# A change to a kernel

A Trainium2 kernel in raw Bass. Each change is traced through the code before it is run; then its result is given, and at the end why.

## The inputs

From the reference program:

~~~python
D_MODEL = 1024
BATCH = 1
SEQ = 2048
DEPTH = 1
MIX_WIDTH = D_MODEL
ATT_WIDTH = MIX_WIDTH // 2
CONV_WIDTH = MIX_WIDTH - ATT_WIDTH
ATT_HEADS = 4
ATT_DH = ATT_WIDTH // (2 * ATT_HEADS)
ATT_VH = 2 * ATT_DH
CONV_GROUPS = 8
CONV_K = 3
D_FF = ((8 * D_MODEL // 3 + 255) // 256) * 256
N_BUCKETS = 32
MAX_DISTANCE = 128
Q_BLOCK = 128
EPS = 1e-6
IN_WIDTH = 3 * ATT_WIDTH + 3 * CONV_WIDTH
kernel_name = 'hybrid_diffattn_shortconv_encoder'
_drawn_inputs = setup_inputs
def setup_inputs(seed: int = 0) -> dict:
    key = jax.random.key(seed)
    ks = jax.random.split(key, 20)
    f32 = jnp.float32
    nrm = lambda k, shape, scale: jax.random.normal(k, shape, f32) * scale
    return {
        'x': jax.random.normal(ks[0], (BATCH, SEQ, D_MODEL), f32),
        'norm_mix_g': 1.0 + nrm(ks[1], (DEPTH, D_MODEL), 0.02),
        'w_in': nrm(ks[2], (DEPTH, D_MODEL, IN_WIDTH), D_MODEL ** -0.5),
        'lambda_q1': nrm(ks[3], (DEPTH, ATT_DH), 0.1),
        'lambda_k1': nrm(ks[4], (DEPTH, ATT_DH), 0.1),
        'lambda_q2': nrm(ks[5], (DEPTH, ATT_DH), 0.1),
        'lambda_k2': nrm(ks[6], (DEPTH, ATT_DH), 0.1),
        'subln_g': 1.0 + nrm(ks[7], (DEPTH, ATT_VH), 0.02),
        'rel_bias': nrm(ks[8], (N_BUCKETS, ATT_HEADS), 0.5),
        'conv_w': nrm(ks[9], (DEPTH, CONV_K, CONV_WIDTH), CONV_K ** -0.5),
        'w_out': nrm(ks[10], (DEPTH, MIX_WIDTH, D_MODEL), MIX_WIDTH ** -0.5),
        'norm_ffn_g': 1.0 + nrm(ks[11], (DEPTH, D_MODEL), 0.02),
        'w_gate': nrm(ks[12], (DEPTH, D_MODEL, D_FF), D_MODEL ** -0.5),
        'w_up': nrm(ks[13], (DEPTH, D_MODEL, D_FF), D_MODEL ** -0.5),
        'w_down': nrm(ks[14], (DEPTH, D_FF, D_MODEL), D_FF ** -0.5),
        'final_g': 1.0 + nrm(ks[15], (D_MODEL,), 0.02),
    }
def setup_inputs(seed=0):
    import zlib
    import numpy as np
    out = dict(_drawn_inputs(seed))
    spreads = {}
    factors = {'lambda_q1': 4.691,
     'lambda_k1': 3.414,
     'lambda_q2': 8.0,
     'subln_g': 5.848,
     'norm_ffn_g': 4.87,
     'final_g': 2.859}
    for name, (base, spread) in spreads.items():
        noise = np.random.default_rng([zlib.crc32(name.encode()), seed]).standard_normal(out[name].shape)
        drawn = base * np.exp(spread * noise) if base else spread * noise
        out[name] = __import__('jax').numpy.asarray(drawn.astype(out[name].dtype))
    for name, factor in factors.items():
        out[name] = (out[name] * factor).astype(out[name].dtype)
    return out
~~~

## The kernel

This version passes the check below. Parts that the changes do not touch are left out, as marked.

~~~python
from contextlib import ExitStack
import concourse.bass as bass
from concourse import mybir
from concourse.alu_op_type import AluOpType as ALU
FP32 = mybir.dt.float32
F32R = mybir.dt.float32r
ACT = mybir.ActivationFunctionType
AXIS = mybir.AxisListType
P = 128
BANK = 512
SEQ, D = 2048, 1024
HEADS, DH = 4, 64
# ... lines 13 to 15 left out
KT = D // P
# ... lines 17 to 28 left out
def build(nc, x, norm_mix_g, w_in, lambda_q1, lambda_k1, lambda_q2, lambda_k2, subln_g, rel_bias, conv_w,
# ... lines 30 to 38 left out
    with ExitStack() as kept:
        def sem(name):
            return kept.enter_context(nc.semaphore(name))
# ... lines 42 to 50 left out
        def placed(offset, name, shape, dt=FP32):
# ... lines 52 to 72 left out
        projected = front.enter_context(nc.psum_tensor("projected", [P, 4 * BANK], FP32))
        u_turned = front.enter_context(nc.psum_tensor("u_turned", [P, 2, KT, P], FP32))
# ... lines 75 to 101 left out
        v_part = [placed(131072 + 8192 * n, f"v_part_{'hi' if n == 0 else 'lo'}", [P, KEY_TILES, P], F32R) for n in range(2)]
        o_t = placed(147456, "o_t", [P, BANK])
        o_sq = placed(149504, "o_sq", [P, BANK])
        q_part = [placed(159744 - 8192 * n, f"q_part_{'hi' if n == 0 else 'lo'}", [P, 2, 2, BANK], F32R) for n in range(2)]
# ... lines 106 to 119 left out
        scores = mid.enter_context(nc.psum_tensor("scores", [P, 2, HALF], FP32))
        tile_turned = mid.enter_context(nc.psum_tensor("tile_turned", [P, 2, 4, P], FP32))
        o_sum = mid.enter_context(nc.psum_tensor("o_sum", [P, BANK], FP32))
        o_norm = mid.enter_context(nc.psum_tensor("o_norm", [P, BANK], FP32))
        mid.close()
        k_loaded, near_loaded, att_stored = map(sem, ("k_loaded", "near_loaded", "att_stored"))
        q_loaded = [sem(f"q_loaded_{i}") for i in range(2)]
# ... lines 127 to 132 stand in the diff
        group_turned, group_hi = sem("group_turned"), sem("group_hi")
        group_lo = sem("group_lo")
        o_ready, o_sq_ready, o_mean_ready, head_mean_ready, head_rstd_ready, spread_ready, att_ready = map(
            sem, ("o_ready", "o_sq_ready", "o_mean_ready", "head_mean_ready", "head_rstd_ready", "spread_ready", "att_ready"))
        def exists(h, t, ahead=0):
            return not isinstance(h, int) or 0 <= 16 * h + t + ahead < 16 * HEADS
# ... lines 139 to 145 left out
        def groups_before(h, t):
            if isinstance(h, int):
                return sum(len(step_groups(0, n)) for n in range(16 * h + t))
            return 68 * h + groups_before(0, t)
        def turned_bank(h, t, index):
            return tile_turned[:, (groups_before(0, 16 * h + t if isinstance(h, int) else t) + index) % 2]
# ... lines 152 to 155 left out
        def weight_scale(triple, r):
            return DH ** -0.5 if isinstance(triple, int) and 3 * triple + r < HEADS else 1.0
        PROLOGUE, LATER = range(0, 8), range(8, 24)
# ... lines 159 to 169 left out
                     "b0 r b1 g0 b2 g1 b3 g2",
                     "a b0 r g0 b1 g1 g2 b2 b3 g3 g4")
        back_psum = ExitStack()
# ... lines 173 to 216 stand in the diff
        z_turned = [banks[:, 4 + 2 * n:6 + 2 * n].rearrange("p b (k q) -> p (b k) q", q=P) for n in range(2)]
        c_bank = [banks[:, b] for b in (0, 1, 4, 5)]
        BANK_OF = (0, 1, 0, 2, 3, 2, 3)
        y_banks = [banks[:, b:b + 2].rearrange("p b n -> p (b n)") for b in (2, 6, 0, 4)]
        rows_dram = nc.dram_tensor("rows_x", (SEQ, D), FP32, kind="Internal").ap()
        z_dram = nc.dram_tensor("z_blocks", (2, 7, 4, P, BANK), FP32, kind="Internal").ap()
        hid_dram = nc.dram_tensor("hidden_t", (F_CHUNKS, P, SEQ), FP32, kind="Internal").ap()
# ... lines 224 to 230 stand in the diff
        rows_stored = [sem(f"rows_stored_{i}") for i in range(2)]
        ffn_gain_loaded, out_gain_loaded = sem("ffn_gain_loaded"), sem("out_gain_loaded")
        o_hi_ready, o_lo_ready, m_hi_ready, m_lo_ready = map(sem, ("o_hi_ready", "o_lo_ready", "m_hi_ready", "m_lo_ready"))
# ... lines 234 to 254 left out
        def _(sp):
# ... lines 256 to 258 left out
            def load_x(sb, j):
                sp.wait_ge(u_ready, 4 * sb + j + 1)
                rows = x_rows[sb * BANK + j * P:sb * BANK + (j + 1) * P, :] if isinstance(sb, int) else x_rows[bass.ds(sb * BANK + j * P, P), :]
                sp.dma_start(x_tile[:, j % 2], rows).then_inc(x_loaded[j % 2], 16)
# ... lines 263 to 278 left out
            def store_first(sb, r):
                sp.wait_ge(piece_staged, 3 + 3 * sb + r + 1)
                rows = slice(sb * BANK, (sb + 1) * BANK) if isinstance(sb, int) else bass.ds(sb * BANK, BANK)
# ... lines 282 to 345 left out
            sp.wait_ge(bias_stored, 16 * HEADS)
# ... lines 347 to 352 left out
            def attention_step(h, t):
                tt = t % 16
                head = h + t // 16
                if t in K_LOAD_STEPS and exists(h, 16):
                    if t == K_LOAD_STEPS[0]:
                        sp.wait_ge(scores_ready, 64 * h + 4 * t)
                    load_k(h + 1, K_LOAD_STEPS.index(t))
                if tt in (2, 3) and exists(h, t):
                    sp.wait_ge(group_turned, groups_before(h, t + 1))
                    load_v(head, tt)
                if t in (8, 9) and exists(h, 16):
                    sp.wait_ge(group_turned, groups_before(h, t - 2))
                    load_v(h + 1, t - 8)
                if t == 10 and exists(h, 16):
                    sp.wait_ge(window_ready, 3 * h + 2)
                    load_near(h + 1)
                if t % 4 == 3 and exists(h, t, -11):
                    sp.wait_ge(att_ready, 4 * h + t // 4 - 2 + 1)
                    back = t // 4 - 2
                    sp.dma_start(att_dram[bass.ds(P * h + P * (back // 4), P), (back % 4) * BANK:(back % 4 + 1) * BANK],
                                 att_out[:, :]).then_inc(att_stored, 16)
                if t % 4 == 3 and exists(h, t, 5):
                    sp.wait_ge(scores_ready, 64 * h + 4 * t + 4)
                    load_q((h, t // 4 + 2))
            for t in PROLOGUE:
                attention_step(0, t)
# ... lines 379 to 392 stand in the diff
            def load_rows(n):
                i = ORDER[n]
                if n >= 2:
                    sp.wait_ge(rows_stored[n % 2], 16 * (n // 2))
                    sp.wait_ge(z_ready, n - 1)
                sp.dma_start(rows[:, n % 2], x_rows[i * P:(i + 1) * P, :]).then_inc(rows_loaded[n % 2], 16)
            def store_rows(n):
                i = ORDER[n]
                sp.wait_ge(rows_added, n + 1)
                sp.dma_start(rows_dram[i * P:(i + 1) * P, :], rows[:, n % 2]).then_inc(rows_stored[n % 2], 16)
            def store_z(pair):
                half, column = pair // 4, pair % 4 * P
                sp.wait_ge(zt_ready, 2 * pair + 2)
                for k, src in ((0, zt[:, 0, 0:4]), (2, zt[:, 0, 4:8]), (6, zt[:, 1, 4:8])):
                    sp.dma_start(z_dram[half, k, :, :, column:column + P].rearrange("k p t -> p k t"), src).then_inc(z_stored[half], 16)
# ... lines 408 to 421 stand in the diff
                                 ).then_inc(gu_loaded[slot], 16)
            for n in range(N_ROWS):
                if n % 2 == 0 and n + 2 < N_ROWS:
                    load_m(n + 2)
                    load_m(n + 3)
                if n == 2:
                    load_gate_up(0, 0)
                if n % 2 == 0 and n >= 2:
                    store_z(n // 2 - 1)
                if n == N_ROWS - 1:
                    sp.wait_ge(o_summed, N_ROWS)
                    for k in (4, 5, 6):
                        sp.dma_start(z_slot[k][1][:, :, :].bitcast(FP32), z_dram[0, k].rearrange("k p t -> p k t")).then_inc(z_placed[k - 4], 16)
                store_rows(n)
                if n + 2 < N_ROWS:
                    load_rows(n + 2)
                if n in (10, 11, 12, 13):
# ... lines 439 to 442 left out
                    sp.dma_start(z_stage[0][:, :, :], z_dram[0, n - 10].rearrange("k p t -> p k t")).then_inc(z_loaded[0], 16)
            def store_hid(half, step, chunk, b):
                sp.wait_ge(hid_ready, 2 + 2 * step + b + 1)
                sp.dma_start(hid_dram[bass.ds(chunk, 1), :, half * HALF + b * BANK:half * HALF + (b + 1) * BANK].rearrange("o p t -> p (o t)"),
                             hid_stage[:, b]).then_inc(hid_stored[b], 16)
            def load_z_next(k):
                sp.wait_ge(z_lo_ready, 7 + k - 2)
                sp.wait_ge(z_stored[1], 16 * 28)
                sp.wait_ge(rows_stored[k % 2], 16 * (N_ROWS // 2))
                sp.dma_start(z_stage[k % 3][:, :, :], z_dram[1, k].rearrange("k p t -> p k t")).then_inc(z_loaded[k % 3], 16)
# ... lines 453 to 458 left out
            sp.wait_ge(z_ready, N_ROWS)
            sp.wait_ge(z_turned_ready, N_ROWS)
# ... lines 461 to 519 left out
        def _(pool):
# ... lines 521 to 530 left out
            def attention_step(h, t):
                if exists(h, t, -1):
                    n, tt, slot_0, slot_1 = 16 * h + t - 1, (t - 1) % 16, (t - 1) % 4, (t - 1) % 2
                    pool.wait_ge(exp_ready, 2 * n + 1)
                    nc.gpsimd.tensor_tensor(ratio[:, slot_1:slot_1 + 1], exp_sum[:, 0, tt:tt + 1], neg_lambda[:, :], ALU.mult).then_inc(ratio_ready, 1)
                    nc.gpsimd.tensor_tensor(sum_0_sq[:, tt:tt + 1], exp_sum[:, 0, tt:tt + 1], exp_sum[:, 0, tt:tt + 1], ALU.mult)
                    pool.wait_ge(ratio_ready, n + 1)
                    pool.wait_ge(recip_ready, n + 1)
                    nc.gpsimd.tensor_scalar(exp_1[:, slot_1], exp_1[:, slot_1], recip_1[:, slot_1:slot_1 + 1], ratio[:, slot_1:slot_1 + 1],
                                            ALU.mult, ALU.mult).then_inc(scaled, 1)
                    pool.wait_ge(scaled, n + 1)
                    nc.gpsimd.tensor_tensor(exp_0[:, slot_0], exp_0[:, slot_0], exp_1[:, slot_1], ALU.add).then_inc(mixed_ready, 1)
                if t % 4 == 1 and exists(h, t, -9):
                    pool.wait_ge(head_mean_ready, 4 * h + t // 4 - 1)
                    nc.gpsimd.tensor_tensor(head_rstd[:, :], head_mean[:, :], neg_half[:, :], ALU.pow).then_inc(head_rstd_ready, 1)
            for t in PROLOGUE:
                attention_step(0, t)
# ... lines 548 to 556 stand in the diff
            for n in range(N_ROWS):
                rsqrt_row(n)
            for group in range(4):
                for j in range(4):
                    n = 4 * group + j
                    pool.wait_ge(y_mean_ready, n + 1)
                    nc.gpsimd.tensor_tensor(y_rstd[:, n:n + 1], y_mean[:, n:n + 1], neg_half[:, 0:1], ALU.pow).then_inc(y_rstd_ready, 1)
                for j in range(4):
                    n = 4 * group + j
                    pool.wait_ge(out_ready, n + 1)
                    pool.dma_start(out[0, n * P:(n + 1) * P, :], y_rows[:, n % 8]).then_inc(out_stored[n % 8], 16)
        @block.scalar
        def _(act):
            for i in range(4):
                act.sem_inc(stored[i], 16)
            def split_weights(triple, r):
                act.wait_ge(w_loaded[r], 16 * triple + 16)
                nc.scalar.activation(w_part[0][:, r], w_raw[:, r], ACT.Copy, scale=weight_scale(triple, r)).then_inc(w_hi_ready, 1)
            def square(sb, j):
# ... lines 576 to 578 left out
                nc.scalar.activation(conv_y[:, 0:D], x_tile[:, j % 2], ACT.Square,
                                     accum_out=sumsq[:, j:j + 1]).then_inc(sumsq_ready, 1)
            def split_u(sb, j):
# ... lines 582 to 584 left out
                else:
                    nc.scalar.activation(wait_col[:, j % 2:j % 2 + 1], identity[:, 0:1], ACT.Copy)
                    at = bass.ds(sb * BANK + j * P, P)
                nc.scalar.activation(u_t[0][:, :, at], u_turned[:, j % 2], ACT.Copy).then_inc(u_hi_ready, 1)
# ... lines 589 to 658 left out
            def exponential(h, t, part):
                rows = exp_0[:, t % 4] if part == 0 else exp_1[:, t % 2]
# ... lines 661 to 663 left out
            def split_group(h, t, index):
# ... lines 665 to 670 left out
                nc.scalar.activation(dst, turned_bank(h, t, index), ACT.Copy).then_inc(group_hi, 1)
            def attention_step(h, t):
                tt, head = t % 16, h + t // 16
                if tt == 0 and t and exists(h, t):
                    act.wait_ge(bias_added, 2 + 64 * h + 4 * t)
                    fill_near(head)
                if tt == 1 and t > 1 and exists(h, t):
                    fill_far(head, 0)
                groups = len(step_groups(h, t))
                for what in ACT_ORDER[t % 4].split():
                    if what == "x1" and exists(h, t, -1):
                        exponential(h, t - 1, 1)
                    if what == "x0" and exists(h, t):
                        exponential(h, t, 0)
                    if what[0] == "g" and int(what[1]) < groups:
                        split_group(h, t, int(what[1]))
                    if what == "o" and exists(h, t, -8):
                        act.wait_ge(o_ready, 4 * h + t // 4 - 1)
                        if not exists(h, t):
                            act.wait_ge(att_ready, 4 * h + t // 4 - 2)
                        nc.scalar.activation(o_t[:, :], o_sum[:, :], ACT.Copy)
                        nc.scalar.activation(o_sq[:, :], o_sum[:, :], ACT.Square).then_inc(o_sq_ready, 1)
                for index in range(ACT_ORDER[t % 4].count("g"), groups):
                    split_group(h, t, index)
                if t == 15 and exists(h, 16):
                    act.wait_ge(bias_added, 2 + 64 * h + 4 * 14)
                    fill_far(h + 1, 1)
# ... lines 698 to 702 left out
            for t in PROLOGUE:
                attention_step(0, t)
# ... lines 705 to 714 stand in the diff
                    act.wait_ge(o_summed, n - 1)
# ... lines 716 to 722 stand in the diff
                    act.wait_ge(z_turned_ready, n)
                nc.scalar.activation(z_tile[:, :], rows[:, n % 2], ACT.Square, accum_out=row_sumsq[:, n:n + 1]).then_inc(row_sumsq_ready, 1)
            def evacuate_z(n):
                act.wait_ge(z_turned_ready, n + 1)
                pair = n // 2
                if pair and n % 2 == 0:
                    act.wait_ge(z_stored[(pair - 1) // 4], 16 * 7 * ((pair - 1) % 4 + 1))
                nc.scalar.activation(zt[:, n % 2], z_turned[n % 2], ACT.Copy).then_inc(zt_ready, 1)
            def split_z(half, k, stage, loads):
# ... lines 732 to 734 left out
                nc.scalar.activation(z_slot[k][0][:, :, :], z_stage[stage][:, :, :], ACT.Copy).then_inc(z_hi_ready, 1)
            def split_placed_z(k):
                act.wait_ge(z_placed[k - 4], 16)
                nc.scalar.activation(z_slot[k][0][:, :, :], z_slot[k][1][:, :, :].bitcast(FP32), ACT.Copy).then_inc(z_hi_ready, 1)
            def split_w(step, slot, k, first=False):
                if not first:
                    act.wait_ge(product_ready, 7 * step - 7 + k + 1)
                src, n_sum = ((g_raw[slot][:, 0:4], 0), (w_sum[:, 1], 2), (g_raw[slot][:, 4:8], 0), (w_sum[:, 2], 3), (w_sum[:, 0], 1),
                              (up_raw[slot][:, 4:8], 0), (w_sum[:, 3], 4))[k]
                act.wait_ge(gu_loaded[slot], 16 * (step - slot) + 32)
                if n_sum:
                    act.wait_ge(w_sum_ready, 4 * step + n_sum)
                nc.scalar.activation(w_slot[k][0][:, :, :], src, ACT.Copy).then_inc(w_hi_ready_2, 1)
            def copy_p_0(step):
                act.wait_ge(product_ready, 7 * step + 1)
                nc.scalar.activation(p_0[:, :], c_bank[0], ACT.Copy).then_inc(p_0_ready, 1)
            def silu_first(step):
                act.wait_ge(product_ready, 7 * step + 3)
                act.wait_ge(hid_ready, 2 * step - 1 + 2)
                nc.scalar.activation(silu_0[:, :], c_bank[0], ACT.Silu).then_inc(silu_0_ready, 1)
            def silu_second(step):
                act.wait_ge(combined, 5 * step + C12 + 5)
                nc.scalar.activation(u_2[:, :], u_2[:, :], ACT.Silu).then_inc(silu_1_ready, 1)
            def gate_up_step(step, slot, later=None):
                copy_p_0(step)
                for k in range(7):
                    if k == 2:
                        silu_first(step)
                    split_w(step + 1, 1 - slot, k)
# ... lines 764 to 772 stand in the diff
                if n + 2 < N_ROWS:
                    split_m(n + 2)
                if n >= 1:
                    evacuate_z(n - 1)
                if n == 6:
                    for k in range(3):
                        split_w(0, 0, k, True)
                if n in (11, 12, 13):
                    split_z(0, n - 11, 0, n - 10)
            act.wait_ge(o_summed, N_ROWS)
# ... lines 783 to 791 stand in the diff
            split_w(1, 1, 1)
            split_placed_z(6)
            act.wait_ge(z_stored[1], 16 * 28)
            silu_first(0)
            for k in range(2, 7):
                split_w(1, 1, k)
# ... lines 798 to 806 left out
            def split_down(group, chunk, slot, parts_used=True):
# ... lines 808 to 811 left out
                nc.scalar.activation(hid_part[slot][0][:, :], hid_raw[:, slot], ACT.Copy).then_inc(f_hi_ready, 1)
                act.wait_ge(down_loaded[slot], 8 * F_CHUNKS * group + 8 * (chunk - slot) + 16)
                nc.scalar.activation(down_part[slot][0][:, :], down_raw[:, slot], ACT.Copy).then_inc(f_hi_ready, 1)
            def square_y(group, j):
                n = 4 * group + j
                act.wait_ge(y_added, n + 1)
                nc.scalar.activation(sink[:, j], y_rows[:, n % 8], ACT.Square, accum_out=y_sumsq[:, n:n + 1]).then_inc(y_sumsq_ready, 1)
# ... lines 819 to 836 left out
        def _(dve):
# ... lines 838 to 975 left out
            def add_bias(h, t, unit):
                part, half = divmod(unit, 2)
                rows = exp_0[:, t % 4] if part == 0 else exp_1[:, t % 2]
# ... lines 979 to 987 left out
            def split_group(h, t, index):
# ... lines 989 to 993 left out
                dve.wait_ge(group_hi, groups_before(h, t) + index + 1)
                nc.vector.tensor_tensor(parts[1][at], turned_bank(h, t, index), parts[0][at].bitcast(FP32), ALU.subtract).then_inc(group_lo, 1)
            def attention_step(h, t):
                tt = t % 16
                if exists(h, t):
                    if tt == 0:
                        dve.wait_ge(window_ready, 3 * (h + t // 16) + 2)
                    if tt == 2:
                        dve.wait_ge(window_ready, 3 * (h + t // 16) + 3)
                groups = len(step_groups(h, t))
                for what in DVE_ORDER[t % 4].split():
                    if what[0] == "b" and exists(h, t):
                        add_bias(h, t, int(what[1]))
                    if what[0] == "g" and int(what[1]) < groups:
                        split_group(h, t, int(what[1]))
                    if what == "r" and exists(h, t, -1):
                        tb, slot = (t - 1) % 16, (t - 1) % 2
                        dve.wait_ge(exp_ready, 32 * h + 2 * t)
                        nc.vector.reciprocal(recip_1[:, slot:slot + 1], exp_sum[:, 1, tb:tb + 1]).then_inc(recip_ready, 1)
                    if what == "h" and exists(h, t, -9):
                        back = (t // 4 - 2) % 4
                        dve.wait_ge(o_mean_ready, 4 * h + t // 4 - 1)
                        nc.vector.scalar_tensor_tensor(head_mean[:, :], sum_0_sq[:, 4 * back:4 * back + 4], EPS, o_norm[:, 0:4],
                                                       ALU.mult, ALU.add).then_inc(head_mean_ready, 1)
                    if what == "a" and exists(h, t, -11):
                        dve.wait_ge(spread_ready, 4 * h + t // 4 - 1)
                        dve.wait_ge(att_stored, 64 * h + 16 * (t // 4 - 2) + 16)
                        nc.vector.scalar_tensor_tensor(att_out[:, :], o_t[:, :], subln_col[:, :], o_norm[:, :],
                                                       ALU.mult, ALU.mult).then_inc(att_ready, 1)
                for index in range(DVE_ORDER[t % 4].count("g"), groups):
                    split_group(h, t, index)
            dve.wait_ge(piece_ready, 12 * QKV_TRIPLES + 12 * CONV_GROUPS)
            dve.wait_ge(conv_evacuated, 4 + 12 * CONV_GROUPS)
            nc.vector.memset(mean_col[:, :], 1.0 / P)
            for t in PROLOGUE:
                attention_step(0, t)
# ... lines 1030 to 1050 stand in the diff
                dve.wait_ge(rows_loaded[n % 2], 16 * (n // 2) + 16)
                nc.vector.tensor_tensor(rows[:, n % 2], o_sums[n % 2], rows[:, n % 2], ALU.add).then_inc(rows_added, 1)
            def norm_rows(n):
                dve.wait_ge(row_sumsq_ready, n + 1)
                nc.vector.tensor_scalar(row_mean[:, n:n + 1], row_sumsq[:, n:n + 1], 1.0 / D, EPS, ALU.mult, ALU.add).then_inc(row_mean_ready, 1)
                dve.wait_ge(row_rstd_ready, n + 1)
                nc.vector.scalar_tensor_tensor(z_tile[:, :], rows[:, n % 2], row_rstd[:, n:n + 1], ffn_gain[:, :],
                                               ALU.mult, ALU.mult).then_inc(z_ready, 1)
            def split_z(half, k, stage):
                dve.wait_ge(z_hi_ready, 7 * half + k + 1)
                nc.vector.tensor_tensor(z_slot[k][1][:, :, :], z_stage[stage][:, :, :], z_slot[k][0][:, :, :].bitcast(FP32),
                                        ALU.subtract).then_inc(z_lo_ready, 1)
            def split_placed_z(k):
                dve.wait_ge(z_hi_ready, k + 1)
                raw = z_slot[k][1][:, :, :]
                nc.vector.tensor_tensor(raw, raw.bitcast(FP32), z_slot[k][0][:, :, :].bitcast(FP32), ALU.subtract).then_inc(z_lo_ready, 1)
            def sum_z(pair):
# ... lines 1068 to 1070 left out
                b11, b21, b12, b22 = zt[:, 0, 0:4], zt[:, 0, 4:8], zt[:, 1, 0:4], zt[:, 1, 4:8]
                t1, t2, t3, t4 = (zt_sum[:, n] for n in range(4))
# ... lines 1073 to 1091 left out
            def split_w(step, slot, k):
                src = (g_raw[slot][:, 0:4], w_sum[:, 1], g_raw[slot][:, 4:8], w_sum[:, 2], w_sum[:, 0], up_raw[slot][:, 4:8], w_sum[:, 3])[k]
                dve.wait_ge(w_hi_ready_2, 7 * step + k + 1)
                nc.vector.tensor_tensor(w_slot[k][1][:, :, :], src, w_slot[k][0][:, :, :].bitcast(FP32), ALU.subtract).then_inc(w_lo_ready_2, 1)
# ... lines 1096 to 1111 left out
            def hidden(step, b):
# ... lines 1113 to 1118 left out
                nc.vector.tensor_tensor(hid_stage[:, b], (up_0, up_1)[b][:, :], (silu_0, u_2)[b][:, :], ALU.mult).then_inc(hid_ready, 1)
            def gate_up_step(step, slot, later=None, next_sums=True):
                for k in range(7):
# ... lines 1122 to 1132 left out
                    split_w(step + 1, 1 - slot, k)
                    if k == 1:
                        sum_weights(step + 1, 1 - slot, 1)
                    if later:
                        later(k)
# ... lines 1138 to 1149 stand in the diff
                    dve.wait_ge(ffn_gain_loaded, 16)
                norm_rows(n)
                if n % 2 == 0 and n >= 2:
# ... lines 1153 to 1156 left out
                if n == 6:
                    for k in range(3):
                        split_w(0, 0, k)
# ... lines 1160 to 1162 left out
            split_w(0, 0, 3)
            make_u_2(0)
            for k in range(4, 7):
                split_w(0, 0, k)
            split_placed_z(4)
            sum_z(N_ROWS // 2 - 1)
# ... lines 1169 to 1171 left out
            split_w(1, 1, 0)
# ... lines 1173 to 1246 left out
        def _(pe):
# ... lines 1248 to 1253 left out
            def product(bank, r, rows):
                for kt in range(KT):
                    for n, (w, u) in enumerate(((0, 0), (0, 1), (1, 0))):
                        last = nc.tensor.matmul(projected[:, bank * BANK:(bank + 1) * BANK], w_part[w][:, r, kt],
# ... lines 1258 to 1260 left out
            def turn_u(sb, j):
                pe.wait_ge(u_ready, 2 + 4 * sb + j + 1)
                pe.wait_ge(u_lo_ready, 4 * sb + j + 1)
                for kt in range(KT):
                    last = nc.tensor.transpose(u_turned[:, j % 2, kt], u_tile[:, j % 2, kt * P:(kt + 1) * P],
# ... lines 1266 to 1300 left out
            def score_unit(h, t, unit):
                part, half = divmod(unit, 2)
                pe.wait_ge(bias_added, 64 * h + 4 * t + unit + 1)
                for n in range(2):
                    for b in range(2):
                        last = nc.tensor.matmul(scores[:, unit % 2, b * BANK:(b + 1) * BANK],
# ... lines 1307 to 1309 left out
                last.then_inc(scores_ready, 1)
            def turn_group(h, t, index):
# ... lines 1312 to 1314 left out
                if q == 0 and tile is not None:
                    pe.wait_ge(mixed_ready, 16 * h + tile + 1)
                pe.wait_ge(group_lo, groups_before(h, t) + index + 1)
                for i in range(4):
# ... lines 1319 to 1322 left out
                    last = nc.tensor.transpose(turned_bank(h, t, index)[:, i], src, identity[:, :])
                last.then_inc(group_turned, 1)
            def value_part(h, t, e):
                for kt in range(2 * e, 2 * e + 2):
                    for n, (v, a) in enumerate(((0, 0), (0, 1), (1, 0))):
                        last = nc.tensor.matmul(o_sum[:, :], v_part[v][:, kt], a_t[a][:, kt],
# ... lines 1329 to 1334 stand in the diff
                    if n == 0 and tile % 4 == 0:
                        pe.wait_ge(q_loaded[tile // 4 % 2], 64 * (2 * h + tile // 8 + 1))
# ... lines 1337 to 1339 left out
            def attention_step(h, t):
                groups = len(step_groups(h, t))
                for what in PE_ORDER[t % 4].split():
                    n = int(what[1:] or 0)
                    if what[0] in "sS":
                        units(h, t, int(what[0] == "S"), n)
                    if what[0] == "g" and n < groups:
                        turn_group(h, t, n)
                    if what[0] == "e" and exists(h, t, -4 - t % 4):
                        if t % 4 == 1 and n % 2 == 0:
                            pe.wait_ge(group_lo, 2 + groups_before(h, t) + n // 2 + 1)
                        if t % 4 == 2:
                            pe.wait_ge(group_lo, 2 + groups_before(h, t))
                        value_part(h, t, n)
                    if what == "M" and exists(h, t, -8):
                        pe.wait_ge(o_sq_ready, 4 * h + t // 4 - 1)
                        for j in range(4):
                            last = nc.tensor.matmul(o_norm[:, j:j + 1], o_sq[:, j * P:(j + 1) * P], mean_col[:, :], start=True, stop=True)
                        last.then_inc(o_mean_ready, 1)
                    if what == "R" and exists(h, t, -10):
                        pe.wait_ge(head_rstd_ready, 4 * h + t // 4 - 1)
                        for j in range(4):
                            last = nc.tensor.matmul(o_norm[:, j * P:(j + 1) * P], head_rstd[:, j:j + 1].to_broadcast([P, P]), identity[:, :],
                                                    start=True, stop=True)
                        last.then_inc(spread_ready, 1)
                for index in range(PE_ORDER[t % 4].count("g"), groups):
                    turn_group(h, t, index)
# ... lines 1367 to 1371 left out
            for t in PROLOGUE:
                attention_step(0, t)
# ... lines 1374 to 1382 stand in the diff
                pe.wait_ge(m_lo_ready, n + 1)
                for kt in range(KT):
                    if n == 0:
                        pe.wait_ge(o_lo_ready, kt + 1)
# ... lines 1387 to 1393 stand in the diff
                pe.wait_ge(z_ready, n + 1)
                if n >= 2:
                    pe.wait_ge(zt_ready, n - 1)
                for kt in range(KT):
                    last = nc.tensor.transpose(z_turned[n % 2][:, kt], z_tile[:, kt * P:(kt + 1) * P], identity[:, :])
                last.then_inc(z_turned_ready, 1)
            def block_product(step, k, fresh=None):
# ... lines 1401 to 1417 left out
                for kt in range(4):
                    for t, (w, z) in enumerate(((0, 0), (0, 1), (1, 0))):
                        last = nc.tensor.matmul(c_bank[BANK_OF[k]], w_slot[k][w][:, kt], z_slot[k][z][:, kt],
                                                start=(kt == 0 and t == 0 and k in (0, 1, 3, 4)), stop=(kt == 3 and t == 2),
                                                skip_group_check=True)
                last.then_inc(product_ready, 1)
            def first_product(k):
# ... lines 1425 to 1432 left out
                for kt in range(4):
                    for t, (w, z) in enumerate(((0, 0), (0, 1), (1, 0))):
                        last = nc.tensor.matmul(c_bank[BANK_OF[k]], w_slot[k][w][:, kt], z_slot[k][z][:, kt],
                                                start=(kt == 0 and t == 0 and k in (0, 1, 3, 4)), stop=(kt == 3 and t == 2),
                                                skip_group_check=True)
# ... lines 1438 to 1443 stand in the diff
            first_product(0)
            first_product(1)
            turn_z(N_ROWS - 1)
            first_product(2)
            pe.wait_ge(zt_ready, N_ROWS - 1)
# ... lines 1449 to 1458 left out
            def down_chunk(group, chunk, slot, fresh=False, final=False):
                n = F_CHUNKS * group + chunk
                pe.wait_ge(f_lo_ready, 2 * n + 2)
                for j in range(4):
# ... lines 1463 to 1466 left out
                    for t, (h, w) in enumerate(((0, 0), (0, 1), (1, 0))):
                        for c in range(2):
                            last = nc.tensor.matmul(y_banks[j][:, c * BANK:(c + 1) * BANK], hid_part[slot][h][:, j * P:(j + 1) * P],
                                                    down_part[slot][w][:, c * BANK:(c + 1) * BANK], start=(fresh and t == 0),
                                                    stop=(final and t == 2))
                    last.then_inc(y_ready, 1)
# ... lines 1473 to 1506 left out
~~~

## The check

Each version is built for the chip and then run in the instruction-level simulator with its race detector on. The run must end, and the outputs must be finite and agree with the reference within bounds. A version can fail by a data race, a semaphore race, a deadlock, NaN or inf, wrong values, a read of memory that it has not written, or a refusal by the build. The simulator fills memory that was never written with NaN and refuses most reads of bytes that still belong to an earlier tile.

## Change 1, to the kernel above

~~~diff
--- before.py
+++ after.py
@@ -127,6 +127,7 @@
         v_loaded = [sem(f"v_loaded_{i}") for i in range(2)]
         window_ready = sem("window_ready")
         scores_ready = sem("scores_ready")
+        first_values_done = sem("first_values_done")
         bias_added = sem("bias_added")
         exp_ready, recip_ready, ratio_ready, scaled, mixed_ready = map(
             sem, ("exp_ready", "recip_ready", "ratio_ready", "scaled", "mixed_ready"))
@@ -173,44 +174,44 @@
         origin = (nc.sbuf_base + 63) // 64 * 64
         def at(offset, name, shape, dt=FP32):
             return nc.alloc_sbuf_tensor_at(name, shape, dt, offset=origin + offset)
-        SLOT = 16384
-        tail = 7 * SLOT
-        z_slot = [[at(SLOT * k + 8192 * n, f"z_{'hi' if n == 0 else 'lo'}_{k}", [P, 4, BANK], F32R) for n in range(2)] for k in range(7)]
-        o_part = [at(3 * SLOT + 32768 * n, f"o_part_{'hi' if n == 0 else 'lo'}", [P, KT, D], F32R) for n in range(2)]
+        z_slot = [[at(start + 8192 * n, f"z_{'hi' if n == 0 else 'lo'}_{k}", [P, 4, BANK], F32R) for n in range(2)]
+                  for k, start in enumerate((0, 16384, 49152, 151552, 177664, 98304, 114688))]
+        o_part = [[at(start + 4096 * n, f"o_part_{'hi' if n == 0 else 'lo'}_{kt}", [P, D], F32R)
+                   for kt, start in enumerate((151552, 159744, 167936, 177664, 185856, 196096, 98304, 106496))] for n in range(2)]
         o_raw = at(0, "o_raw", [P, KT, D])
-        m_part = [at(tail + 8192 * n, f"m_part_{'hi' if n == 0 else 'lo'}", [P, 2, KT, P], F32R) for n in range(2)]
-        m_raw = at(tail + 16384, "m_raw", [P, 2, KT, P])
-        ffn_gain = at(tail + 24576, "ffn_gain", [P, D])
-        rows = at(tail + 28672, "rows", [P, 2, D])
-        z_tile = at(tail + 36864, "z_tile", [P, D])
-        zt = at(tail + 40960, "zt", [P, 2, KT, P])
-        zt_sum = at(tail + 49152, "zt_sum", [P, 4, 4, P])
-        w_at = [81920 + 4096 * k for k in range(3)] + [4096 * k for k in range(4)]
-        w_slot = [[at(tail + w_at[k] + 2048 * n, f"w_{'hi' if n == 0 else 'lo'}_{k}", [P, 4, P], F32R) for n in range(2)] for k in range(7)]
-        z_stage = [at(tail + offset, f"z_stage_{i}", [P, 4, BANK]) for i, offset in enumerate((73728, 28672, 49152))]
-        p_0 = at(tail + 16384, "p_0", [P, BANK])
-        u_2 = at(tail + 18432, "u_2", [P, BANK])
-        u_3 = at(tail + 20480, "u_3", [P, BANK])
-        up_1 = at(tail + 22528, "up_1", [P, BANK])
-        up_0 = at(tail + 40960, "up_0", [P, BANK])
-        silu_0 = at(tail + 43008, "silu_0", [P, BANK])
-        hid_stage = at(tail + 45056, "hid_stage", [P, 2, BANK])
-        g_raw = [at(tail + 57344, "gate_raw_0", [P, KT, P]), at(tail + 24576, "gate_raw_1", [P, KT, P])]
-        up_raw = [at(tail + 61440, "up_raw_0", [P, KT, P]), at(tail + 36864, "up_raw_1", [P, KT, P])]
-        w_sum = at(tail + 65536, "w_sum", [P, 4, 4, P])
-        down_raw = at(tail + 49152, "down_raw", [P, 2, D])
-        hid_raw = at(tail + 28672, "hid_raw", [P, 2, BANK])
-        hid_part = [[at(SLOT * s + 2048 * n, f"hid_{'hi' if n == 0 else 'lo'}_{s}", [P, BANK], F32R) for n in range(2)] for s in range(2)]
-        down_part = [[at(SLOT * s + 4096 + 4096 * n, f"down_{'hi' if n == 0 else 'lo'}_{s}", [P, D], F32R) for n in range(2)] for s in range(2)]
-        y_rows = at(2 * SLOT, "y_rows", [P, 8, D])
-        out_gain = at(4 * SLOT, "out_gain", [P, D])
-        sink = at(5 * SLOT, "sink", [P, 4, D])
-        row_sumsq = at(tail + 94208, "row_sumsq", [P, 16])
-        row_mean = at(tail + 94272, "row_mean", [P, 16])
-        row_rstd = at(tail + 94336, "row_rstd", [P, 16])
-        y_sumsq = at(tail + 94400, "y_sumsq", [P, 16])
-        y_mean = at(tail + 94464, "y_mean", [P, 16])
-        y_rstd = at(tail + 94528, "y_rstd", [P, 16])
+        m_part = [at(114688 + 8192 * n, f"m_part_{'hi' if n == 0 else 'lo'}", [P, 2, KT, P], F32R) for n in range(2)]
+        m_raw = at(32768, "m_raw", [P, 2, KT, P])
+        rows = at(40960, "rows", [P, 2, D])
+        zt = at(65536, "zt", [P, 2, KT, P])
+        zt_sum = at(73728, "zt_sum", [P, 4, 4, P])
+        ffn_gain = at(139264, "ffn_gain", [P, D])
+        z_tile = at(143360, "z_tile", [P, D])
+        w_at = ((147456, 149504), (204288, 206336), (208384, 194048), (167936, 169984), (172032, 174080), (40960, 43008), (45056, 47104))
+        w_slot = [[at(w_at[k][n], f"w_{'hi' if n == 0 else 'lo'}_{k}", [P, 4, P], F32R) for n in range(2)] for k in range(7)]
+        z_stage = [at(offset, f"z_stage_{i}", [P, 4, BANK]) for i, offset in enumerate((131072, 196096, 73728))]
+        p_0 = at(32768, "p_0", [P, BANK])
+        u_2 = at(34816, "u_2", [P, BANK])
+        u_3 = at(36864, "u_3", [P, BANK])
+        up_1 = at(38912, "up_1", [P, BANK])
+        up_0 = at(65536, "up_0", [P, BANK])
+        silu_0 = at(67584, "silu_0", [P, BANK])
+        hid_stage = at(69632, "hid_stage", [P, 2, BANK])
+        g_raw = [at(81920, "gate_raw_0", [P, KT, P]), at(139264, "gate_raw_1", [P, KT, P])]
+        up_raw = [at(86016, "up_raw_0", [P, KT, P]), at(143360, "up_raw_1", [P, KT, P])]
+        w_sum = at(90112, "w_sum", [P, 4, 4, P])
+        down_raw = at(73728, "down_raw", [P, 2, D])
+        hid_raw = at(196096, "hid_raw", [P, 2, BANK])
+        hid_part = [[at(16384 * s + 2048 * n, f"hid_{'hi' if n == 0 else 'lo'}_{s}", [P, BANK], F32R) for n in range(2)] for s in range(2)]
+        down_part = [[at(16384 * s + 4096 + 4096 * n, f"down_{'hi' if n == 0 else 'lo'}_{s}", [P, D], F32R) for n in range(2)] for s in range(2)]
+        y_rows = at(98304, "y_rows", [P, 8, D])
+        out_gain = at(151552, "out_gain", [P, D])
+        sink = at(177664, "sink", [P, 4, D])
+        row_sumsq = at(211008, "row_sumsq", [P, 16])
+        row_mean = at(211072, "row_mean", [P, 16])
+        row_rstd = at(211136, "row_rstd", [P, 16])
+        y_sumsq = at(211200, "y_sumsq", [P, 16])
+        y_mean = at(211264, "y_mean", [P, 16])
+        y_rstd = at(211328, "y_rstd", [P, 16])
         banks = back_psum.enter_context(nc.psum_tensor("banks", [P, 8, BANK], FP32))
         back_psum.close()
         o_sums = [banks[:, 2 * n:2 * n + 2].rearrange("p b n -> p (b n)") for n in range(2)]
@@ -224,7 +225,7 @@
         ORDER = [8 * half + i + 4 * b for half in range(2) for i in range(4) for b in range(2)]
         N_ROWS = len(ORDER)
         STEPS = 2 * F_CHUNKS
-        mid_done = sem("mid_done")
+        len_groups = groups_before(HEADS - 1, LATER.stop)
         o_loaded = [sem(f"o_loaded_{i}") for i in range(KT)]
         m_loaded = [sem(f"m_loaded_{i}") for i in range(2)]
         rows_loaded = [sem(f"rows_loaded_{i}") for i in range(2)]
@@ -379,14 +380,13 @@
             for h in range(HEADS - 1):
                 for t in LATER:
                     attention_step(h, t)
-            for t in LATER:
+            for t in range(LATER.start, 16):
                 attention_step(HEADS - 1, t)
-            sp.wait_ge(att_stored, 16 + 16 * 16)
-            sp.wait_ge(mid_done, 4)
             def load_m(n):
                 if n >= 2:
                     sp.wait_ge(m_lo_ready, n - 1)
                 i = ORDER[n]
+                sp.wait_ge(att_stored, 16 + 16 * (4 * HEADS - 3 + i // 4))
                 for part, src in ((slice(0, 4), att_dram), (slice(4, 8), conv_dram)):
                     sp.dma_start(m_raw[:, n % 2, part], src.rearrange("(kt p) s -> p kt s", p=P)[:, :, i * P:(i + 1) * P]
                                  ).then_inc(m_loaded[n % 2], 16)
@@ -408,14 +408,18 @@
                 for done, (n, k) in enumerate(((0, 4), (2, 3), (1, 1), (3, 5))):
                     sp.wait_ge(zt_sum_ready, 4 * pair + done + 1)
                     sp.dma_start(z_dram[half, k, :, :, column:column + P].rearrange("k p t -> p k t"), zt_sum[:, n]).then_inc(z_stored[half], 16)
+            sp.wait_ge(scores_ready, 64 * HEADS)
+            for kt in range(KT):
+                sp.dma_start(o_raw[:, kt], w_out[0, kt * P:(kt + 1) * P, :]).then_inc(o_loaded[kt], 16)
+            sp.wait_ge(first_values_done, 1)
             load_m(0)
-            sp.dma_start(o_raw[:, 0], w_out[0, 0:P, :]).then_inc(o_loaded[0], 16)
             load_m(1)
-            for kt in range(1, KT):
-                sp.dma_start(o_raw[:, kt], w_out[0, kt * P:(kt + 1) * P, :]).then_inc(o_loaded[kt], 16)
+            attention_step(HEADS - 1, 19)
+            sp.wait_ge(o_ready, 4 * HEADS)
             load_rows(0)
             load_rows(1)
             sp.dma_start(ffn_gain[:, :], norm_ffn_g[0:1, :].to_broadcast([P, D])).then_inc(ffn_gain_loaded, 16)
+            attention_step(HEADS - 1, 23)
             def load_gate_up(chunk, slot):
                 for raw, w in ((g_raw, w_gate), (up_raw, w_up)):
                     sp.dma_start(raw[slot][:, :, :], w[0].rearrange("(kt p) n -> p kt n", p=P)[:, :, bass.ds(chunk * P, P)]
@@ -548,9 +552,9 @@
             for h in range(HEADS - 1):
                 for t in LATER:
                     attention_step(h, t)
-            for t in LATER:
+            for t in range(LATER.start, 20):
                 attention_step(HEADS - 1, t)
-            pool.sem_inc(mid_done, 1)
+            attention_step(HEADS - 1, 21)
             def rsqrt_row(n):
                 pool.wait_ge(row_mean_ready, n + 1)
                 nc.gpsimd.tensor_tensor(row_rstd[:, n:n + 1], row_mean[:, n:n + 1], neg_half[:, 0:1], ALU.pow).then_inc(row_rstd_ready, 1)
@@ -705,10 +709,8 @@
             for h in range(HEADS - 1):
                 for t in LATER:
                     attention_step(h, t)
-            for t in LATER:
+            for t in range(LATER.start, 20):
                 attention_step(HEADS - 1, t)
-            act.sem_inc(mid_done, 1)
-            act.wait_ge(mid_done, 4)
             def split_m(n):
                 act.wait_ge(m_loaded[n % 2], 32 * (n // 2) + 32)
                 if n >= 2:
@@ -716,7 +718,7 @@
                 nc.scalar.activation(m_part[0][:, n % 2], m_raw[:, n % 2], ACT.Copy).then_inc(m_hi_ready, 1)
             def split_o(kt):
                 act.wait_ge(o_loaded[kt], 16)
-                nc.scalar.activation(o_part[0][:, kt], o_raw[:, kt], ACT.Copy).then_inc(o_hi_ready, 1)
+                nc.scalar.activation(o_part[0][kt][:, :], o_raw[:, kt], ACT.Copy).then_inc(o_hi_ready, 1)
             def square_rows(n):
                 act.wait_ge(rows_added, n + 1)
                 if n:
@@ -764,9 +766,15 @@
                     if later:
                         later(k)
                 silu_second(step)
+            act.wait_ge(bias_added, 2 + 64 * HEADS)
+            act.wait_ge(mixed_ready, 16 * HEADS)
+            act.wait_ge(group_turned, len_groups)
+            for kt in range(4):
+                split_o(kt)
             split_m(0)
-            for kt in range(KT):
+            for kt in range(4, KT):
                 split_o(kt)
+            attention_step(HEADS - 1, 20)
             split_m(1)
             for n in range(N_ROWS):
                 square_rows(n)
@@ -783,9 +791,12 @@
             split_z(0, 3, 0, 4)
             split_w(0, 0, 3, True)
             copy_p_0(0)
-            for k in range(4, 7):
+            split_w(0, 0, 4, True)
+            evacuate_z(N_ROWS - 1)
+            act.wait_ge(rows_stored[0], 16 * (N_ROWS // 2))
+            act.wait_ge(rows_stored[1], 16 * (N_ROWS // 2))
+            for k in range(5, 7):
                 split_w(0, 0, k, True)
-            evacuate_z(N_ROWS - 1)
             split_placed_z(4)
             split_placed_z(5)
             split_w(1, 1, 0)
@@ -1030,21 +1041,19 @@
             for h in range(HEADS - 1):
                 for t in LATER:
                     attention_step(h, t)
-            for t in LATER:
+            for t in range(LATER.start, 18):
                 attention_step(HEADS - 1, t)
-            dve.sem_inc(mid_done, 1)
             dve.sem_inc(combined, 5)
             dve.sem_inc(hid_ready, 2)
             dve.sem_inc(hid_stored[0], 16)
             dve.sem_inc(hid_stored[1], 16)
-            dve.wait_ge(mid_done, 4)
             def split_m(n):
                 dve.wait_ge(m_hi_ready, n + 1)
                 nc.vector.tensor_tensor(m_part[1][:, n % 2], m_raw[:, n % 2], m_part[0][:, n % 2].bitcast(FP32),
                                         ALU.subtract).then_inc(m_lo_ready, 1)
             def split_o(kt):
                 dve.wait_ge(o_hi_ready, kt + 1)
-                nc.vector.tensor_tensor(o_part[1][:, kt], o_raw[:, kt], o_part[0][:, kt].bitcast(FP32),
+                nc.vector.tensor_tensor(o_part[1][kt][:, :], o_raw[:, kt], o_part[0][kt][:, :].bitcast(FP32),
                                         ALU.subtract).then_inc(o_lo_ready, 1)
             def add_rows(n):
                 dve.wait_ge(o_summed, n + 1)
@@ -1138,12 +1147,20 @@
                 if next_sums:
                     sum_weights(step + 2, slot, 0)
                 hidden(step, 1)
+            for kt in range(4):
+                split_o(kt)
             split_m(0)
-            for kt in range(KT):
+            attention_step(HEADS - 1, 18)
+            attention_step(HEADS - 1, 19)
+            for kt in range(4, KT):
                 split_o(kt)
             split_m(1)
             for n in range(N_ROWS):
                 add_rows(n)
+                if n == 0:
+                    attention_step(HEADS - 1, 21)
+                if n == 1:
+                    attention_step(HEADS - 1, 23)
                 if n + 2 < N_ROWS:
                     split_m(n + 2)
                 if n == 0:
@@ -1329,6 +1346,8 @@
                                                 start=(kt == 0 and n == 0), stop=(kt == KEY_TILES - 1 and n == 2))
                 if e == 7:
                     last.then_inc(o_ready, 1)
+                if e == 1 and h == HEADS - 1 and t >= 16:
+                    last.then_inc(first_values_done, 1)
             def units(h, t, ahead, n):
                 tile = t + ahead
                 if exists(h, tile):
@@ -1374,9 +1393,8 @@
             for h in range(HEADS - 1):
                 for t in LATER:
                     attention_step(h, t)
-            for t in LATER:
+            for t in range(LATER.start, 20):
                 attention_step(HEADS - 1, t)
-            pe.sem_inc(mid_done, 1)
             def project_tile(n):
                 if n >= 2:
                     pe.wait_ge(rows_added, n - 1)
@@ -1387,7 +1405,7 @@
                     for t, (m, w) in enumerate(((0, 0), (0, 1), (1, 0))):
                         for b in range(2):
                             last = nc.tensor.matmul(o_sums[n % 2][:, b * BANK:(b + 1) * BANK], m_part[m][:, n % 2, kt],
-                                                    o_part[w][:, kt, b * BANK:(b + 1) * BANK], start=(kt == 0 and t == 0),
+                                                    o_part[w][kt][:, b * BANK:(b + 1) * BANK], start=(kt == 0 and t == 0),
                                                     stop=(kt == KT - 1 and t == 2))
                 last.then_inc(o_summed, 1)
             def turn_z(n):
@@ -1438,6 +1456,10 @@
                 last.then_inc(product_ready, 1)
             for n in range(N_ROWS):
                 project_tile(n)
+                if n == 0:
+                    attention_step(HEADS - 1, 20)
+                if n == 1:
+                    attention_step(HEADS - 1, 22)
                 if n >= 1:
                     turn_z(n - 1)
             pe.wait_ge(rows_added, N_ROWS - 1)
~~~

### Trace

1. Hunks in order.
- `first_values_done`: a new semaphore.
- Back-phase SBUF offsets: `z_slot` 2 to 6, `o_part` (now one tensor per kt), `m_raw`, `rows`, `zt`, the `w_slot` pairs, stages and statistics all move.
- `mid_done` is removed and `len_groups` is added.
- SP: last-head steps stop at 15. `load_m` gains a wait on `att_stored`. The `o_raw` loads move ahead, `attention_step(HEADS - 1, 19)` and `(…, 23)` go between loads, and the `mid_done` wait goes.
- Pool: steps to 19, then 21.
- ACT: steps to 19, three waits, reordered splits, step 20. Later, `split_w(0, 0, 4)` and `evacuate_z` are moved and two `rows_stored` waits are added.
- DVE: steps to 17, then 18 and 19 between splits; 21 and 23 inside the row loop.
- PE: `first_values_done` at e == 1; steps to 19, then 20 and 22 inside the row loop.

2. Which tail steps still have work? For h = 3, `exists(h, t, ahead)` needs 48 + t + ahead < 64. ACT "o" (ahead −8) runs at t = 16 and 20. DVE "h" (−9) runs at 17 and 21, Pool's pow likewise. PE "R" (−10) can run at 18 and 22. DVE "a" and the SP store (−11) run at 19 and 23. The steps kept cover these. PE_ORDER is left out, so the exact placement of "M" and "R" is not printed; the `exists` offsets fit 20 and 22.

3. Does ACT's `act.wait_ge(group_turned, len_groups)` block against DVE having stopped at step 17? At t = 17 PE's value parts wait `2 + groups_before(h, t) + n // 2 + 1` for even n, so the last tile's four groups are likely in step 17, which DVE has issued. At t = 18 the wait is only `2 + groups_before(h, t)`. The body of `step_groups` is left out; on these indices no group of 18 or later is needed. Nothing printed shows a cycle here.

4. Does `load_m` read stored attention? For n = 0, i = 0: the wait is 16 + 16·(16 − 3 + 0) = 224, thirteen stores over the initial 16, which is head 3's first column. For n = 1, i = 4: 240, fourteen stores. SP issued the fourteenth at t = 15 (`att_ready` 4·3 + 3 − 2 + 1 = 14). One `att_out` buffer serialises the stores, since DVE "a" waits for the preceding `att_stored` count. Both waits are met and mean full stores.

5. SP step 19. It waits `att_ready` ≥ 12 + 4 − 2 + 1 = 15. DVE reaches "a" of step 19 after `split_o(0..3)` and `split_m(0)`. Those need `o_raw` and m tile 0, both issued by SP before step 19. "a" also needs `spread_ready` 15 (PE step 18) and `att_stored` 192 + 32 + 16 = 240, fourteen stores. This closes.

6. ACT step 20 waits `o_ready` 16 and `att_ready` 12 + 5 − 2 = 15. The latter is DVE step 19, issued ahead of `split_o(4)` on DVE. DVE's step 19 does not need ACT's step 20. Closed. PE `project_tile(0)` then needs `o_lo_ready` 8 and `m_lo_ready` 1, both reachable. PE step 20 follows it, and DVE's step 21 after `add_rows(0)` takes `o_mean_ready` 16.

7. PSUM overlay: `o_sums[0]` is banks 0 and 1, `o_sums[1]` banks 2 and 3, the old `scores`. ACT's wait `bias_added` ≥ 2 + 256 precedes `o_hi_ready`, hence `project_tile(0)`. `z_turned[1]` is banks 6 and 7, overlaying `o_sum` and `o_norm`. `turn_z(1)` waits `z_ready` 2, produced by `norm_rows(1)`, which stands after DVE step 23 in DVE's queue, so the last `o_norm` read would be behind it. The Trainium skill calls the VectorE queue strict FIFO, so the ordering holds if those instructions are reached.

8. Are they reached? SP step 23 comes after the `ffn_gain` load and before the row loop. It issues `sp.wait_ge(att_ready, 4 * h + t // 4 - 2 + 1)` = 12 + 5 − 2 + 1 = 16. `att_ready` rises once per DVE "a": h = 0, t = 11 gives 1 (SP waits for exactly 1 there), h = 3, t = 19 gives 15, and t = 23 gives 16. The sixteenth comes only from DVE step 23.

9. Where is DVE step 23? The loop runs `add_rows(n)`, step 21 if n == 0, step 23 if n == 1, `split_m(n + 2)`, then `norm_rows(n)`. At n = 0: `add_rows(0)`, step 21, then `split_m(2)`, which waits `m_hi_ready` ≥ 3. Step 23 stands behind this wait, in the n = 1 trip.

10. Who gives `m_hi_ready` 3? ACT `split_m(2)`, which waits `m_loaded[0]` ≥ 32·1 + 32 = 64. `load_m(0)` brings two DMAs, 32. The other 32 come from `load_m(2)`. Is `load_m(2)` issued anywhere before SP step 23? Only `load_m(0)` and `load_m(1)` are called ahead. `load_m(n + 2)` is at the head of SP's row loop at n = 0, after step 23. An initial credit on `m_loaded[0]` would let `split_m(0)` pass its wait of 32 before its data, so the counts fit none.

11. The circle is therefore: SP at `att_ready` 16 → DVE step 23 → DVE `split_m(2)` at `m_hi_ready` 3 → ACT `split_m(2)` at `m_loaded[0]` 64 → SP `load_m(2)`, queued behind the `att_ready` wait. Each is an in-order queue, so timing cannot break it. In the earlier code the attention stores all came before the loop and did not depend on row-loop work.

12. Remaining places. `rows` and `ffn_gain` are loaded behind `o_ready` 16, so v reads under 139264 are finished. `o_part[0]` at 151552 lies on the old `q_part`, covered by the bias wait after all scores. Placements of `a_t` and `exp_*` are left out, so overlaps with them cannot be settled. The moved `evacuate_z` and `rows_stored` waits lie after the stall.

13. Weighing: the printed overlays met before the stall have ordering lines, and no certain race was found ahead of it. The cycle in step 11 occurs on every schedule during the first row trip. The forecast is a deadlock with SP, ACT and DVE waiting in a ring and PE starved behind them.

Verdict before the run: it deadlocks (chance of passing: 3 in 100).

### Result

The version deadlocked.

~~~text
DeadlockException: Deadlock detected!
simulate(): machine quiescent with 34 timeline(s) still parked — deadlock:
  core 0 I-12261: parked on SemWait { wait: SyncWait { sync_type: semaphore, id: 190, ant_name: Some("z_ready"), wait_mode: sem_ge_imm, wait_value: Some(1), wait_reg: None }, receive_overhead_ns: 29 }
  core 0 I-2052: parked on SemWait { wait: SyncWait { sync_type: semaphore, id: 188, ant_name: Some("row_mean_ready"), wait_mode: sem_ge_imm, wait_value: Some(1), wait_reg: None }, receive_overhead_ns: 35 }
[cut]
~~~

## Trying a fix

Step 11 found this ring. The message's `z_ready` 1 and `row_mean_ready` 1 both belong to `norm_rows(0)`, stuck behind DVE's `split_m(2)`; the rest is cut. SP's step 23 must follow `load_m(2)`, yet precede `load_m(9)`, which needs `att_stored` 272, so trip 1 fits.

~~~diff
--- before.py
+++ after.py
@@ -420,5 +420,4 @@
             load_rows(1)
             sp.dma_start(ffn_gain[:, :], norm_ffn_g[0:1, :].to_broadcast([P, D])).then_inc(ffn_gain_loaded, 16)
-            attention_step(HEADS - 1, 23)
             def load_gate_up(chunk, slot):
                 for raw, w in ((g_raw, w_gate), (up_raw, w_up)):
@@ -438,4 +437,6 @@
                         sp.dma_start(z_slot[k][1][:, :, :].bitcast(FP32), z_dram[0, k].rearrange("k p t -> p k t")).then_inc(z_placed[k - 4], 16)
                 store_rows(n)
+                if n == 1:
+                    attention_step(HEADS - 1, 23)
                 if n + 2 < N_ROWS:
                     load_rows(n + 2)
~~~

`load_m(2)`, `load_m(3)` and `load_rows(2)` now precede the `att_ready` 16 wait, and DVE's step 23 needs only fifteen stores. `load_rows(3)` needs `z_ready` 2, which follows DVE's step 23, so no ring remains there. The last store precedes `load_m(9)`. The risk left is in overlays first reached after the old stall: the left-out place of `att_out`, and the moved slots over `rows`. Chance of passing: 82 in 100.

The patched version passed the check.

The pass confirms that moving SP's step 23 ends the ring and that no later deadlock stood behind it; the patched version was not run on a chip. The patch cures the fault and gives up no ordering freedom: `load_rows(3)`, the next load behind the moved wait, needs `z_ready` 2 anyway, which follows DVE's step 23. The check found no other place to mend. The change's other hunks were not tested alone.

## Why change 1 failed

The deciding rule is that each queue issues in program order, so a wait may not stand ahead of an instruction on which its own increment depends. Before the change, DVE ran every step of `LATER` ahead of `mid_done` and of its first `split_m`, so no attention increment stood behind row-loop work. A chip's in-order queues would hang too (not run).

The trace in hindsight. The cause was reached. Steps 8 to 11 decided it, and the failing run stalls where they put it, before `norm_rows(0)`. Step 2's placing of "R" rested on the left-out PE_ORDER, and step 3's group count on the left-out `step_groups`. The park at `row_mean_ready` 1 is likely Pool's `rsqrt_row(0)`, past Pool's step 21, which would mean that the earlier waits of steps 3 to 6 had been met. The overlays left open in step 12 are not settled by the failing run; the patched version keeps those addresses and passed in the simulator.

To carry over. When a tail step is moved into the next phase's loops on several queues, find, for each wait that was moved or that counts a moved increment, the increment's place on its own queue, and check that nothing ahead of that increment needs, directly or through other queues, what the waiting queue issues later.
